# A change to a kernel

A Trainium2 kernel in raw Bass. Each change is traced through the code before it is run; then its result is given, and at the end why.

## The inputs

From the reference program:

~~~python
D_MODEL = 1024
BATCH = 1
SEQ = 256
DEPTH = 2
DEC_BATCH = 8
DEC_SEQ = 4
PAST_LEN = 2048
PAGE_SIZE = 128
N_META = 16
POOL_WINDOWS = (2, 4, 8, 16)
N_POOL_GROUPS = len(POOL_WINDOWS)
POOL_GROUP = D_MODEL // N_POOL_GROUPS
POOL_CTX = max(POOL_WINDOWS) - 1
CONV_WIDTH = 31
CONV_CTX = CONV_WIDTH - 1
D_FF = ((8 * D_MODEL // 3 + 255) // 256) * 256
N_EXPERTS = 8
TOP_K = 2
N_POOL_LAYERS = (DEPTH + 1) // 2
N_CONV_LAYERS = DEPTH // 2
DEEPNORM_ALPHA = float((2 * DEPTH) ** 0.25)
DEEPNORM_BETA = float((8 * DEPTH) ** -0.25)
LN_EPS = 1e-5
kernel_name = "hybrid_pool_conformer_deepnorm_moe_step"
_drawn_inputs = setup_inputs
def setup_inputs(seed: int = 0) -> dict:
    key = jax.random.key(seed)
    ks = jax.random.split(key, 32)
    n = lambda k, shape, s: jax.random.normal(k, shape, jnp.float32) * s
    D, F, E = D_MODEL, D_FF, N_EXPERTS
    NP, NC = N_POOL_LAYERS, N_CONV_LAYERS
    return {
        "x_prompt": n(ks[0], (BATCH, SEQ, D), 1.0),
        "x_sample": n(ks[1], (DEC_BATCH, DEC_SEQ, D), 1.0),
        "state_pool": n(ks[2], (NP, DEC_BATCH, POOL_CTX, D), 1.0),
        "state_conv": n(ks[3], (NC, DEC_BATCH, CONV_CTX, D), 0.5),
        "meta": n(ks[4], (N_META, D), 1.0),
        "pool_w": n(ks[5], (NP, N_POOL_GROUPS, POOL_GROUP, POOL_GROUP), DEEPNORM_BETA * POOL_GROUP ** -0.5),
        "pool_scale": 1.0 + n(ks[6], (NP, D), 0.1),
        "conv_w1": n(ks[7], (NC, D, 2 * D), D ** -0.5),
        "conv_b1": n(ks[8], (NC, 2 * D), 0.02),
        "conv_dw": n(ks[9], (NC, CONV_WIDTH, D), CONV_WIDTH ** -0.5),
        "conv_dw_b": n(ks[10], (NC, D), 0.02),
        "conv_ln_g": 1.0 + n(ks[11], (NC, D), 0.05),
        "conv_ln_b": n(ks[12], (NC, D), 0.02),
        "conv_w2": n(ks[13], (NC, D, D), DEEPNORM_BETA * D ** -0.5),
        "conv_b2": n(ks[14], (NC, D), 0.02),
        "ln_mix_g": 1.0 + n(ks[15], (DEPTH, D), 0.05),
        "ln_mix_b": n(ks[16], (DEPTH, D), 0.02),
        "ln_ffn_g": 1.0 + n(ks[17], (DEPTH, D), 0.05),
        "ln_ffn_b": n(ks[18], (DEPTH, D), 0.02),
        "ffn_w_gate": n(ks[19], (NP, D, F), D ** -0.5),
        "ffn_w_up": n(ks[20], (NP, D, F), D ** -0.5),
        "ffn_w_down": n(ks[21], (NP, F, D), DEEPNORM_BETA * F ** -0.5),
        "moe_router": n(ks[22], (NC, D, E), D ** -0.5),
        "moe_w_gate": n(ks[23], (NC, E, D, F), D ** -0.5),
        "moe_w_up": n(ks[24], (NC, E, D, F), D ** -0.5),
        "moe_w_down": n(ks[25], (NC, E, F, D), DEEPNORM_BETA * F ** -0.5),
    }
def setup_inputs(seed=0):
    import zlib
    import numpy as np
    out = dict(_drawn_inputs(seed))
    spreads = {}
    factors = {'conv_b1': 2.691,
     'conv_dw_b': 3.008,
     'conv_ln_g': 2.682,
     'conv_ln_b': 10.099,
     'conv_b2': 4.054}
    for name, (base, spread) in spreads.items():
        noise = np.random.default_rng([zlib.crc32(name.encode()), seed]).standard_normal(out[name].shape)
        drawn = base * np.exp(spread * noise) if base else spread * noise
        out[name] = __import__('jax').numpy.asarray(drawn.astype(out[name].dtype))
    for name, factor in factors.items():
        out[name] = (out[name] * factor).astype(out[name].dtype)
    return out
~~~

## The kernel

This version passes the check below. Parts that the changes do not touch are left out, as marked.

~~~python
from contextlib import ExitStack
import concourse.bass as bass
from concourse import mybir
F32 = mybir.dt.float32
F32R = mybir.dt.float32r
I32 = mybir.dt.int32
U32 = mybir.dt.uint32
ALU = mybir.AluOpType
ACT = mybir.ActivationFunctionType
AX = mybir.AxisListType
P = 128
RAW = 11
SPLIT = 3
# ... lines 14 to 16 left out
def build_trunk(nc, x_prompt, x_sample, state_pool, state_conv, meta, pool_w, pool_scale, conv_w1,
# ... lines 18 to 21 left out
    D = x_prompt.shape[2]
    KC = D // P
    SEQ = x_prompt.shape[1]
    SB, ST_ = x_sample.shape[:2]
    META = meta.shape[0]
    PCTX = state_pool.shape[2]
    CCTX = state_conv.shape[2]
    TAPS = conv_dw.shape[1]
    F = ffn_w_gate.shape[2]
    E = moe_router.shape[2]
    NPR = META + SEQ
    NS = SB * ST_
    NT = NPR + NS
    NM = SEQ + NS
    ALPHA = float(4) ** 0.25
    HALF = D // 2
    TW = 256
    TR = 2
    NJ = F // TW
    FC = F // P
    IN_ROWS = (P, P, NT - 2 * P)
    OUT_ROWS = (P, P, NM - 2 * P)
    T_DOWN = 2 * NJ
    T_W1 = 3 * NJ
    NW1 = 2 * D // TW
    T_W2 = T_W1 + NW1
# ... lines 48 to 53 stand in the diff
        split_at = ring_at + RAW * 8192
        const_at = split_at + 2 * SPLIT * 8192
        place = [const_at]
        def at(name, shape, dt, offset):
            assert offset % 32 == 0, (name, offset)
            return nc.alloc_sbuf_tensor_at(name, shape, dt, offset=offset)
# ... lines 60 to 67 left out
        w_hi = [at(f"w_hi{i}", [P, 2048], F32R, split_at + 16384 * i) for i in range(SPLIT)]
        w_lo = [at(f"w_lo{i}", [P, 2048], F32R, split_at + 16384 * i + 8192) for i in range(SPLIT)]
        ident = const("ident", [P, P])
        mean_mat = const("mean_mat", [P, P])
        ones = const("ones", [P, P])
        before = const("before", [P, P])
# ... lines 74 to 93 left out
        def area(name, shape, dt, offset):
            n = 4
            for s in shape[1:]:
                n *= s
            assert work + offset + n <= end, (name, work + offset + n - end)
            return at(name, shape, dt, work + offset)
# ... lines 100 to 123 left out
        UP = CCTX + NPR
        UEXT = UP + SB * (CCTX + ST_)
# ... lines 126 to 128 left out
        unat = area("unat", [32, 2, D], F32, A4)
        cacc = area("cacc", [P, KC, NM], F32, A4 + 8192)
# ... lines 131 to 133 left out
        uc_hi = area("uc_hi", [P, NPE, UW], F32R, XB)
        uc_lo = area("uc_lo", [P, NPE, UW], F32R, XB + NPE * UW * 4)
        prod = area("prod", [P, 2, NS, TAPS], F32, 2 * XB)
        dw_lo = area("dw_lo", [P, TAPS, NPE], F32, A4 + 8192 + KC * NM * 4)
        dw_hi = area("dw_hi", [P, TAPS, NPE], F32R, A4 + 8192 + (KC - 1) * NM * 4)
        M0 = XB
        xn_hi = area("xn_hi", [P, 3, D], F32R, M0)
        xn_lo = area("xn_lo", [P, 3, D], F32R, M0 + 12288)
        acc = area("acc", [P, 3, D], F32, M0 + 24576)
        logits_t = area("logits_t", [E, NM], F32, M0 + 24576)
# ... lines 144 to 157 stand in the diff
        sel = area("sel", [P, 3, P], F32R, 8192)
        ps = [ctx.enter_context(nc.psum_tensor(f"bank{i}", [P, 512], F32)) for i in range(8)]
        def sem(name):
            return ctx.enter_context(nc.semaphore(name))
        raw_landed = [sem(f"raw_landed{i}") for i in range(RAW)]
# ... lines 163 to 168 left out
        rows_landed = sem("rows_landed")
# ... lines 170 to 172 left out
        split_ready = sem("split_ready")
        tile_used = sem("tile_used")
        consts_ready = sem("consts_ready")
        ctx_zeroed = sem("ctx_zeroed")
# ... lines 177 to 196 left out
        xlo_done = sem("xlo_done")
        silu_done = sem("silu_done")
        h_done = sem("h_done")
# ... lines 200 to 225 left out
        acc_ready = sem("acc_ready")
        sel_ready = sem("sel_ready")
        rows_gathered = sem("rows_gathered")
        rows_out = sem("rows_out")
        gathered = sem("gathered")
        xg_hi_done = sem("xg_hi_done")
        xg_lo_done = sem("xg_lo_done")
        h_turned = sem("h_turned")
        ht_hi_done = sem("ht_hi_done")
        ht_lo_done = sem("ht_lo_done")
        sel_turned = sem("sel_turned")
        sel_t_done = sem("sel_t_done")
# ... lines 238 to 248 left out
        V_SCALE, V_B1, V_DWB, V_CG, V_CB, V_B2, V_MG, V_MB, V_FG, V_FB, V_DW = (
            0, 8, 24, 32, 40, 48, 56, 72, 88, 96, 104)
        def v(col):
            return vec[:, col:col + 1]
        def wide(t):
# ... lines 254 to 259 stand in the diff
        norms = [
            (lambda c: zT[:, c, :], NT, V_MG, V_MB),
            (lambda c: zT[:, c, :], NT, V_FG, V_FB),
            (lambda c: cacc[:, c, :], NM, V_CG, V_CB),
            (lambda c: zT[:, c, META:NT], NM, V_MG + KC, V_MB + KC),
# ... lines 265 to 271 left out
        T_CONVJ = N_IN
        T_UJ = T_CONVJ + len(CONV_JOBS)
        T_XJ = T_UJ + len(U_JOBS)
        A_IN = 5
        A_CONV = A_IN + len(CONV_JOBS)
        A_U = A_CONV + len(U_JOBS)
        AHEAD = 3
        SCAT = 6 * (E + 1)
        SCATTER_BANKS = (1, 4, 5, 3, 6, 7)
        MEAN_LAG = 2
        KEEP_BUSY = 12
        MEAN_AHEAD = 4
        U_BANKS = (6, 7, 0, 1)
        Z_BEFORE = (0, KC, 2 * KC, 2 * KC)
        DIAGS = [(q, k0, min(k0 + 16, TAPS)) for q in range(Q0, KC) for k0 in (0, 16)]
        POOL_CHUNKS = 5
        ACT_DIAGS = (5,)
        def diag_slot(j):
            return (T_W2 + j) % SPLIT
        block = ctx.enter_context(nc.Block())
        def sampled_windows(engine, c, buffer):
            first = uext[:, c, UP:UP + 1]
            windows = bass.AP(tensor=first.tensor, offset=first.offset,
                              ap=[first.ap[0], [1, SB], [SB, ST_], [SB, TAPS]])
            taps = dw_cols[:, :, c].unsqueeze(1).unsqueeze(1).to_broadcast([P, SB, ST_, TAPS])
            return engine.tensor_tensor(prod[:, buffer].rearrange("p (b t) k -> p b t k", b=SB), windows, taps, ALU.mult)
        @block.sync
        def _(sp):
            def load(t, src, dst):
                if t >= RAW:
                    sp.wait_ge(split_ready, t - RAW + 1)
                elif t == FIRST_BORROWED:
                    sp.wait_ge(z_done, KC)
                sp.dma_start(dst(raw[t % RAW]), src).then_inc(raw_landed[t % RAW], 16)
            def load_vectors():
                rows = [(pool_scale[0:1], 1), (conv_b1[0:1], 2), (conv_dw_b[0:1], 1), (conv_ln_g[0:1], 1),
                        (conv_ln_b[0:1], 1), (conv_b2[0:1], 1), (ln_mix_g, 2), (ln_mix_b, 2),
                        (ln_ffn_g[0:1], 1), (ln_ffn_b[0:1], 1)]
                r0 = 0
                for src, k in rows:
                    sp.dma_start(vrows[r0:r0 + KC * k, 0, :],
                                  src.rearrange("a (c p) -> (a c) p", p=P)).then_inc(vec_landed, 16)
                    r0 += KC * k
                dw_rows = conv_dw[0].rearrange("k (c p) -> (k c) p", p=P)
                for i in range(2):
                    sp.dma_start(vrows[0:124, 1 + i, :], dw_rows[124 * i:124 * i + 124, :]).then_inc(vec_landed, 16)
                sp.dma_start(router[:], moe_router[0].rearrange("(c p) e -> p c e", p=P)).then_inc(router_landed, 16)
            sp.dma_start(xin[META:P, 0, :], x_prompt[0, 0:P - META, :]).then_inc(x_landed[0], 16)
            sp.dma_start(xin[:, 1, :], x_prompt[0, P - META:2 * P - META, :]).then_inc(x_landed[1], 16)
            sp.dma_start(xin[META:META + NS, 2, :], x_sample.rearrange("b t d -> (b t) d")).then_inc(x_landed[2], 16)
            sp.dma_start(poolw[:], pool_w[0].rearrange("g (c p) e -> p g c e", p=P)).then_inc(poolw_landed, 16)
            for i in range(NJ):
                for k, w in ((0, ffn_w_gate), (1, ffn_w_up)):
                    load(2 * i + k, w[0, :, i * TW:(i + 1) * TW].rearrange("(c p) f -> p c f", p=P), wide)
                if i == 0:
                    load_vectors()
            for i in range(NJ):
                load(T_DOWN + i, ffn_w_down[0, i * TW:(i + 1) * TW, :].rearrange("(c p) f -> p c f", p=P), tall)
            for i in range(NW1 // 2):
                for k in range(2):
                    lo = k * D + i * TW
                    load(T_W1 + 2 * i + k, conv_w1[0, :, lo:lo + TW].rearrange("(c p) f -> p c f", p=P), wide)
            sp.wait_ge(jlo_done, NJ)
            for i in range(2):
                sp.dma_start(sconv[0:4 * CCTX, i, :],
                             state_conv[0, 4 * i:4 * i + 4].rearrange("b j d -> (b j) d")).then_inc(sconv_landed, 16)
# ... lines 338 to 355 stand in the diff
                src, dst = expert_tile(e, j) if j < TE else expert_tile(e + 1, j - TE)
                sp.dma_start(dst(raw[t % RAW]), src).then_inc(raw_landed[t % RAW], 16)
            for j in range(AHEAD):
                load_expert(0, 0, j)
            sp.dma_start(new_pool_prompt[0, 0], x_prompt[0, SEQ - PCTX:SEQ, :]).then_inc(stored, 16)
            sp.dma_start(new_pool_sample[0, :, 0:PCTX - ST_, :], state_pool[0, :, ST_:PCTX, :]).then_inc(stored, 16)
            sp.dma_start(new_pool_sample[0, :, PCTX - ST_:PCTX, :], x_sample).then_inc(stored, 16)
            sp.dma_start(new_conv_sample[0, :, 0:CCTX - ST_, :], state_conv[0, :, ST_:CCTX, :]).then_inc(stored, 16)
            sp.wait_ge(evac_a, A_U)
            sp.dma_start(new_conv_prompt[0, 0], unat[0:CCTX, 0, :]).then_inc(u_stored, 16)
            for t in range(ST_):
                sp.dma_start(new_conv_sample[0, :, CCTX - ST_ + t, :],
                             unat[t * SB:(t + 1) * SB, 1, :]).then_inc(u_stored, 16)
            def one_pass(r):
                with sp.Fori(0, E - 1) as e:
                    for j in range(AHEAD, TE + AHEAD):
                        load_expert(r * E + e, e, j)
# ... lines 373 to 381 stand in the diff
                with sp.Fori(1, 3) as r:
# ... lines 383 to 388 stand in the diff
                    sp.dma_start(y_prompt[0, i * P:(i + 1) * P, :], acc[:, i, :]).then_inc(stored, 16)
                else:
                    sp.dma_start(y_sample.rearrange("b t d -> (b t) d"), acc[0:NS, i, :]).then_inc(stored, 16)
            sp.wait_ge(u_stored, 16 * (1 + ST_))
            sp.wait_ge(stored, 16 * (4 + 3))
        @block.gpsimd
        def _(pool):
            pool.memset(ident[:], 0.0).then_inc(pool_step, 1)
            pool.wait_ge(pool_step, 1)
            pool.affine_select(out=ident[:], in_=ident[:], compare_op=ALU.not_equal, fill=1.0, base=0,
                               pattern=[[-1, P]], channel_multiplier=1).then_inc(consts_ready, 1)
            pool.memset(mean_mat[:], 1.0 / D).then_inc(consts_ready, 1)
# ... lines 401 to 415 left out
            for step in plan:
                j = int(step[1])
                if step[0] == "d":
                    q, k0, k1 = DIAGS[j]
                    if j < SPLIT:
                        pool.wait_ge(tile_used, T_W2 + j - SPLIT + 1)
                    else:
                        pool.wait_ge(diag_used, j - SPLIT + 1)
                    out = w_lo[diag_slot(j)][:, 0:(k1 - k0) * P].rearrange("p (k m) -> p k m", m=P)
                    pool.tensor_tensor(out, ident[:].unsqueeze(1).to_broadcast([P, k1 - k0, P]),
                                       dw_lo[:, k0:k1, q - Q0:q - Q0 + 1].to_broadcast([P, k1 - k0, P]),
                                       ALU.mult).then_inc(diag_lo_done, 1)
                else:
                    if j == 0:
                        pool.wait_ge(u_done, KC)
                        pool.wait_ge(tile_used, T_W2)
# ... lines 432 to 438 left out
            pool.memset(sel_t[:].bitcast(F32), 0.0).then_inc(nothing_ready, 1)
# ... lines 440 to 442 left out
        def _(act):
# ... lines 444 to 446 left out
            def hi(t, n=None):
                if n is None:
                    act.wait_ge(raw_landed[t % RAW], 16 * (t // RAW + 1))
                    if t >= SPLIT:
                        act.wait_ge(tile_used, t - SPLIT + 1)
                else:
                    act.wait_ge(raw_landed[t % RAW], n * (16 * TE // RAW) + 16 * (t // RAW + 1))
                    act.wait_ge(tile_used, n * TE + (t - SPLIT + 1))
                act.copy(w_hi[t % SPLIT][:], raw[t % RAW][:]).then_inc(hi_ready, 1)
            n_evac = 0
            for job, (i, half) in enumerate(IN_JOBS):
                c0 = half * 4
                src = ps[job % 8][:, :].rearrange("p (c n) -> p c n", c=4)
# ... lines 460 to 465 left out
                elif half == 1 and i in (0, 1):
                    act.wait_ge(turned, job + 1)
                    act.copy(pext[:, c0:c0 + 4, PCTX + P * i:PCTX + P * (i + 1)], src).then_inc(evac_a, 1)
# ... lines 469 to 516 left out
            for i in range(NJ):
                hi(2 * i + 2)
                hi(2 * i + 3)
                act.wait_ge(tile_used, 2 * i + 1)
                for s in range(2):
                    q = 2 * i + s
                    if q >= 2:
                        act.wait_ge(h_done, q - 1)
                    act.activation(sg[s][:], ps[2 * (q % 4)][:, 0:NT], ACT.Silu).then_inc(silu_done, 1)
            for i in range(-1, NJ):
                if i >= 0:
                    hi(T_DOWN + i + 2)
                if i + 1 < NJ:
                    act.wait_ge(h_done, 2 * (i + 2))
                    if i >= 1:
                        act.wait_ge(tile_used, T_DOWN + i)
                    act.copy(h_hi[(i + 1) % 2][:], h[:, 2 * i + 2:2 * i + 4, :]).then_inc(jhi_done, 1)
            norm(1, ACT.Sigmoid)
            for k, (i, half) in enumerate(CONV_JOBS):
                act.wait_ge(turned, T_CONVJ + k + 1)
                src = ps[2 + k][:, :].rearrange("p (c n) -> p c n", c=4)
# ... lines 538 to 543 left out
            def diag_hi(j):
                q, k0, k1 = DIAGS[j]
                if j < SPLIT:
                    act.wait_ge(tile_used, T_W2 + j - SPLIT + 1)
                else:
                    act.wait_ge(diag_used, j - SPLIT + 1)
# ... lines 550 to 557 left out
            for i in range(NW1 // 2):
# ... lines 559 to 564 left out
                act.wait_ge(tile_used, T_W1 + 2 * i + 2)
# ... lines 566 to 571 left out
            def uc_split(c):
                act.wait_ge(u_done, Q0 + c + 1)
                act.copy(uc_hi[:, c, :], uext[:, Q0 + c, META:META + UW]).then_inc(uc_hi_done, 1)
# ... lines 575 to 603 left out
            for k, (i, half) in enumerate(X_JOBS):
# ... lines 605 to 608 left out
                cols = slice(half * HALF, (half + 1) * HALF)
                act.copy(xn_hi[0:n, i, cols], ps[(3 + k) % 8][0:n, :]).then_inc(xhi_done, 1)
            act.wait_ge(gap_ready, 1)
            act.activation(prob[:, :, 1:2], prob[:, :, 0:1], ACT.Exp).then_inc(exp_done, 1)
            preload(ACT.Silu)
            for k, (i, half) in enumerate(X_JOBS):
                n = OUT_ROWS[i]
                act.wait_ge(xlo_done, 3 * KC + k + 1)
                act.mul(acc[0:n, i, half * HALF:(half + 1) * HALF], ps[(3 + k) % 8][0:n, :],
                        ALPHA).then_inc(acc_ready, 1)
            act.wait_ge(u_stored, 16 * (1 + ST_))
            def xg_evac(g):
# ... lines 621 to 662 stand in the diff
            def one_pass(r):
                rows_evac(r * E)
                xg_evac(r * E)
                with act.Fori(0, E - 1) as e:
                    one_expert(r, e, False)
# ... lines 668 to 670 left out
            largest = act.value_load(most_i[0:1, 0:1], min_val=0, max_val=NM)
            with act.If(largest > P):
                with act.Fori(1, 3) as r:
                    for j in range(AHEAD):
                        hi(T_MOE + j, r * E)
# ... lines 676 to 681 left out
        def _(pe):
# ... lines 683 to 745 left out
            def feature_block(banks, n, t, blocks, x_base=None):
                wh, wl = wide(w_hi[t % SPLIT]), wide(w_lo[t % SPLIT])
                for c in range(KC):
                    if x_base is not None:
                        pe.wait_ge(xlo_done, x_base + c + 1)
                    for bank, s in zip(banks, blocks):
                        cols = slice(s * P, (s + 1) * P)
# ... lines 753 to 757 left out
            for i in range(NJ):
                for kind in range(2):
                    t = 2 * i + kind
                    pe.wait_ge(split_ready, t + 1)
                    if t == 0:
                        last = feature_block((ps[0], ps[2]), NT, t, (0, 1), x_base=0)
                    for s in range(2 if t else 0):
                        q = 2 * i + s
                        if q >= 4:
                            pe.wait_ge(h_done, q - 3)
# ... lines 768 to 770 left out
            for i in range(NJ):
# ... lines 772 to 774 left out
                wh, wl = tall(w_hi[t % SPLIT]), tall(w_lo[t % SPLIT])
                for s in range(TR):
                    for c in range(KC):
                        cols = slice(c * P, (c + 1) * P)
# ... lines 779 to 782 left out
                        if i == NJ - 1 and s == TR - 1:
                            if c < KC - 1:
                                last.then_inc(down_done, 1)
                            else:
                                last.then_inc(tile_used, 1)
                            if c >= MEAN_LAG:
                                mean_part(1, [c - MEAN_LAG])
                if i < NJ - 1:
                    last.then_inc(tile_used, 1)
# ... lines 792 to 801 left out
            for i in range(NW1 // 2):
                for kind in range(2):
                    t = T_W1 + 2 * i + kind
                    pe.wait_ge(split_ready, t + 1)
# ... lines 806 to 812 left out
                    last.then_inc(tile_used, 1)
            pe.wait_ge(u_done, KC)
            for k, (part, half) in enumerate(U_JOBS):
                dst = ps[U_BANKS[k]]
                for c in range(4):
                    f = 4 * half + c
                    src = uext[:, f, UP - CCTX:UP] if part == 0 else uext[:, f, UP + CCTX * SB:UEXT]
# ... lines 820 to 822 left out
            for j, (q, k0, k1) in enumerate(DIAGS):
# ... lines 824 to 827 left out
                for k in range(k0, k1):
                    cols = slice((k - k0) * P, (k - k0 + 1) * P)
# ... lines 830 to 835 left out
            for i in range(NW2):
                t = T_W2 + i
                pe.wait_ge(split_ready, t + 1)
# ... lines 839 to 841 left out
                last.then_inc(tile_used, 1)
# ... lines 843 to 875 left out
            last.then_inc(counted, 1)
            def gather_rows(g):
                pe.wait_ge(sel_ready, g + 1)
                for i in range(3):
                    if i == 2:
# ... lines 881 to 887 stand in the diff
            def gather_turn(g):
                for half in range(2):
# ... lines 890 to 896 stand in the diff
                for k in range(6):
                    i, half = k // 2, k % 2
                    n = OUT_ROWS[i]
                    for m, y in enumerate((yy_hi, yy_lo)):
                        last = pe.matmul(ps[SCATTER_BANKS[k]][0:n, :], sel_t[:, P * i:P * i + n],
                                         y[:, half * HALF:(half + 1) * HALF], start=(m == 0), stop=(m == 1))
                    last.then_inc(spread, 1)
# ... lines 904 to 944 stand in the diff
                    if j >= 1:
                        turn_h(j - 1)
                    if j == 1:
                        pe.wait_ge(summed, scattered + 3)
                        for i in range(3):
                            m = OUT_ROWS[i]
                            turned = pe.transpose(ps[5][:, P * i:P * i + m], sel[0:m, i, :].bitcast(F32),
                                                ident[0:m, 0:m])
# ... lines 953 to 975 stand in the diff
                with pe.Fori(0, E - 1) as e:
                    one_expert(r, e, False)
                one_expert(r, E - 1, True)
                scatter((r * E + E) * 2 + r + 1)
            pe.wait_ge(acc_ready, 1)
# ... lines 981 to 983 left out
            largest = pe.value_load(most_i[0:1, 0:1], min_val=0, max_val=NM)
# ... lines 985 to 988 left out
        def _(dve):
# ... lines 990 to 994 left out
            def lo(t, n=None):
                dve.wait_ge(hi_ready, t + 1 if n is None else n * TE + (t + 1))
                dve.tensor_tensor(w_lo[t % SPLIT][:], raw[t % RAW][:], w_hi[t % SPLIT][:],
                                  ALU.subtract).then_inc(split_ready, 1)
            for job, (i, half) in enumerate(IN_JOBS):
                src = ps[job % 8][:, :].rearrange("p (c n) -> p c n", c=4)
                if half == 0 and i in (0, 1):
                    dve.wait_ge(turned, job + 1)
                    dve.tensor_copy(pext[:, 0:4, PCTX + P * i:PCTX + P * (i + 1)], src).then_inc(evac_v, 1)
# ... lines 1004 to 1013 left out
            def residual(chunks):
                for c in chunks:
                    dve.wait_ge(pooled, c + 1)
                    dve.scalar_tensor_tensor(out=zT[:, c, :], in0=ps[c][:, 0:NT], scalar=v(V_SCALE + c),
                                             in1=zT[:, c, :], op0=ALU.mult, op1=ALU.add).then_inc(z_done, 1)
# ... lines 1019 to 1052 left out
            def norm(L):
# ... lines 1054 to 1061 left out
                for c in range(KC):
                    dve.tensor_tensor(z(c), z(c), ps[0][:, 0:n], ALU.subtract).then_inc(xc_done, 1)
# ... lines 1064 to 1077 left out
                for c in range(KC):
                    dve.scalar_tensor_tensor(out=z(c), in0=z(c), scalar=v(g + c), in1=rs[:, 0:n],
                                             op0=ALU.mult, op1=ALU.mult).then_inc(yg_done, 1)
# ... lines 1081 to 1123 left out
            def convolve(pair, count):
                for _ in range(count):
                    for q in (2 * pair, 2 * pair + 1):
                        k = taps_done[q]
                        out, src = cacc[:, q, 0:SEQ], uext[:, q, META + k:META + k + SEQ]
# ... lines 1129 to 1137 left out
            for i in range(NW1 // 2):
# ... lines 1139 to 1145 left out
                for s in range(2):
                    q = 2 * i + s
                    dve.wait_ge(sig_done, q + 1)
                    src = ps[2 * (q % 4)]
# ... lines 1150 to 1160 left out
            def sum_windows(c):
                if c < POOL_CHUNKS:
                    dve.wait_ge(prod_done, c + 1)
                    dve.tensor_reduce(cacc[:, c, SEQ:NM], prod[:, 0], AX.X, ALU.add).then_inc(prod_used, 1)
# ... lines 1165 to 1185 left out
            for i in range(NW2):
                lo(T_W2 + 2 + i)
                dve.wait_ge(tile_used, T_W2 + i + 1)
                for s in range(2):
                    q = 2 * i + s
                    dve.wait_ge(scaled, KC + q + 1)
                    dve.tensor_tensor(zT[:, q, META:NT], zT[:, q, META:NT], ps[q][:, 0:NM], ALU.add).then_inc(z_done, 1)
# ... lines 1193 to 1195 left out
            dve.tensor_copy(logits_t[:], ps[0][0:E, 0:NM]).then_inc(logits_out, 1)
# ... lines 1197 to 1207 left out
            dve.tensor_tensor(prob[:, :, 0:1], top_v[:, :, 1:2], top_v[:, :, 0:1], ALU.subtract).then_inc(gap_ready, 1)
# ... lines 1209 to 1217 left out
            def rows_low(k):
# ... lines 1219 to 1223 left out
                cols = slice(half * HALF, (half + 1) * HALF)
                dve.tensor_tensor(xn_lo[0:n, i, cols], ps[(3 + k) % 8][0:n, :], xn_hi[0:n, i, cols],
                                  ALU.subtract).then_inc(xlo_done, 1)
# ... lines 1227 to 1235 left out
            def select(e):
                for i in range(3):
                    last = dve.tensor_scalar(sel[:, i, :], slot_no[:], slot_of[:, i, bass.ds(e, 1)], None, ALU.is_equal)
                last.then_inc(sel_ready, 1)
# ... lines 1240 to 1259 left out
            def add_scattered(col, done, halves):
                for k in halves:
                    i, half = k // 2, k % 2
                    n = OUT_ROWS[i]
                    cols = slice(half * HALF, (half + 1) * HALF)
                    dve.wait_ge(spread, done + (k + 1))
                    dve.scalar_tensor_tensor(out=acc[0:n, i, cols], in0=ps[SCATTER_BANKS[k]][0:n, :],
                                             scalar=gate[0:n, i, bass.ds(col, 1)], in1=acc[0:n, i, cols],
                                             op0=ALU.mult, op1=ALU.add).then_inc(summed, 1)
            def xg_low(g):
# ... lines 1270 to 1309 stand in the diff
                    dve.tensor_tensor(yy_lo[:, cols], ps[6 + k][:, :], yy_hi[:, cols],
                                      ALU.subtract).then_inc(yy_lo_done, 1)
            def one_pass(r):
                with dve.Fori(0, E - 1) as e:
                    one_expert(r, e, False)
                one_expert(r, E - 1, True)
                dve.wait_ge(summed, r * SCAT + 6 * E)
                for i in range(3):
# ... lines 1318 to 1320 left out
                    for k in range(2):
                        dve.bn_stats(stats[0:n, i, k, :], acc[0:n, i, k * HALF:(k + 1) * HALF]).then_inc(fin_half, 1)
# ... lines 1323 to 1325 left out
            dve.wait_ge(acc_ready, 6)
# ... lines 1327 to 1329 left out
            with dve.If(largest > P):
                with dve.Fori(1, 3) as r:
                    dve.wait_ge(gathered, r * (2 * E))
                    dve.wait_ge(sel_turned, r * E)
                    dve.tensor_scalar(slot_of[:, :, 0:E], slot_of[:, :, 0:E], float(P), None,
                                      ALU.subtract).then_inc(slots_moved, 1)
# ... lines 1336 to 1345 left out
            dve.wait_ge(rows_landed, 32)
            dve.wait_ge(fin_stats, 3)
            for i in range(3):
                n = OUT_ROWS[i]
                dve.scalar_tensor_tensor(out=acc[0:n, i, :], in0=acc[0:n, i, :], scalar=mv[0:n, i, 0:1],
                                         in1=g_row[0:n, :], op0=ALU.subtract, op1=ALU.mult).then_inc(fin_g, 1)
# ... lines 1352 to 1354 left out
                dve.scalar_tensor_tensor(out=acc[0:n, i, :], in0=acc[0:n, i, :], scalar=std3[0:n, i:i + 1],
                                         in1=b_row[0:n, :], op0=ALU.mult, op1=ALU.add).then_inc(fin_out, 1)
# ... lines 1357 to 1378 left out
~~~

## The check

Each version is built for the chip and then run in the instruction-level simulator with its race detector on. The run must end, and the outputs must be finite and agree with the reference within bounds. A version can fail by a data race, a semaphore race, a deadlock, NaN or inf, wrong values, a read of memory that it has not written, or a refusal by the build. The simulator fills memory that was never written with NaN and refuses most reads of bytes that still belong to an earlier tile.

## Change 1, to the kernel above

~~~diff
--- before.py
+++ after.py
@@ -48,6 +48,8 @@
     NW2 = D // TW
     T_MOE = T_W2 + NW2
     TE = 3 * NJ
+    NB = NJ // 2 + 1
+    BW = 2 * TW
     assert TE % RAW == 0 and TE % SPLIT == 0
     with ExitStack() as ctx:
         ring_at = 16512
@@ -144,14 +146,14 @@
         M1 = M0 + 36864
         xg_hi = area("xg_hi", [P, KC, P], F32R, M1)
         xg_lo = area("xg_lo", [P, KC, P], F32R, M1 + 4096)
-        hn = area("hn", [P, TW], F32, M1 + 8192)
+        hn = area("hn", [P, BW], F32, M1 + 8192)
         stats = area("stats", [P, 3, 2, 6], F32, M1 + 8192)
-        sgn = area("sgn", [P, TW], F32, M1 + 9216)
-        ht_hi = area("ht_hi", [P, TR, P], F32R, M1 + 10240)
-        ht_lo = area("ht_lo", [P, TR, P], F32R, M1 + 11264)
-        sel_t = area("sel_t", [P, NM], F32R, M1 + 12288)
-        g_row = area("g_row", [P, D], F32, M1 + 13440)
-        b_row = area("b_row", [P, D], F32, M1 + 17536)
+        sgn = area("sgn", [P, BW], F32, M1 + 10240)
+        ht_hi = area("ht_hi", [P, 2 * TR, P], F32R, M1 + 12288)
+        ht_lo = area("ht_lo", [P, 2 * TR, P], F32R, M1 + 14336)
+        sel_t = area("sel_t", [P, NM], F32R, M1 + 16384)
+        g_row = area("g_row", [P, D], F32, M1)
+        b_row = area("b_row", [P, D], F32, M1 + 4096)
         yy_hi = area("yy_hi", [P, D], F32R, 0)
         yy_lo = area("yy_lo", [P, D], F32R, 4096)
         xg_rows = area("xg_rows", [P, D], F32, 0)
@@ -254,6 +256,15 @@
             return t[:, :].rearrange("p (k f) -> p k f", k=KC)
         def tall(t):
             return t[:, :].rearrange("p (k f) -> p k f", k=TR)
+        def quad(t):
+            return t[:, :].rearrange("p (k f) -> p k f", k=KC // 2)
+        FIRST = [0] + [6 * b - 2 for b in range(1, NB)]
+        def halves(b):
+            return 2 if b < NB - 1 else 1
+        def gate_end(b):
+            return FIRST[b] + halves(b) - 1
+        def up_end(b):
+            return FIRST[b] + 2 * halves(b) - 1
         pext_s = pext[:, :, PCTX + NPR:PEXT].rearrange("p c (b j) -> p c b j", b=SB)
         uext_s = uext[:, :, UP:UEXT].rearrange("p c (j b) -> p c b j", b=SB)
         dw_cols = vec[:, V_DW:V_DW + KC * TAPS].rearrange("p (k c) -> p k c", c=KC)
@@ -338,18 +349,19 @@
             for i in range(NW2):
                 load(T_W2 + i, conv_w2[0, :, i * TW:(i + 1) * TW].rearrange("(c p) f -> p c f", p=P), wide)
             def expert_tile(e, j):
-                if j < 2:
-                    kind, i = j, 0
-                elif j == TE - 1:
-                    kind, i = 2, NJ - 1
-                else:
-                    kind, i = (j + 1) % 3, (j + 1) // 3
-                    i -= kind == 2
-                if kind == 2:
-                    src = moe_w_down[0].rearrange("e (j r) f -> (e j) r f", r=TW)[bass.ds(e * NJ + i, 1)]
-                    return src.rearrange("o (c p) f -> p (o c) f", p=P), tall
-                w = (moe_w_gate, moe_w_up)[kind]
-                return w[0, bass.ds(e, 1), :, i * TW:(i + 1) * TW].rearrange("o (c p) f -> p (o c) f", p=P), wide
+                b = max(k for k in range(NB) if FIRST[k] <= j)
+                at_tile = j - FIRST[b]
+                if at_tile < 2 * halves(b):
+                    w = (moe_w_gate, moe_w_up)[at_tile // halves(b)]
+                    if b == NB - 1:
+                        src, r0, rows, view = w, 0, D, wide
+                    else:
+                        src, r0, rows, view = w, at_tile % 2 * HALF, HALF, quad
+                    cols = slice(b * BW, min((b + 1) * BW, F))
+                    return src[0, bass.ds(e, 1), r0:r0 + rows, cols].rearrange("o (c p) f -> p (o c) f", p=P), view
+                i = 2 * (b - 1) + at_tile - 2 * halves(b)
+                src = moe_w_down[0].rearrange("e (j r) f -> (e j) r f", r=TW)[bass.ds(e * NJ + i, 1)]
+                return src.rearrange("o (c p) f -> p (o c) f", p=P), tall
             def load_expert(n, e, j):
                 t = T_MOE + j
                 sp.wait_ge(split_ready, n * TE + (t - RAW + 1))
@@ -373,9 +385,6 @@
                 for j in range(AHEAD, TE):
                     load_expert(r * E + (E - 1), E - 1, j)
             one_pass(0)
-            sp.wait_ge(acc_ready, 6)
-            sp.dma_start(g_row[:], ln_ffn_g[1, :].partition_broadcast(P)).then_inc(rows_landed, 16)
-            sp.dma_start(b_row[:], ln_ffn_b[1, :].partition_broadcast(P)).then_inc(rows_landed, 16)
             sp.wait_ge(flag_ready, 1)
             largest = sp.value_load(most_i[0:1, 0:1], min_val=0, max_val=NM)
             with sp.If(largest > P):
@@ -383,6 +392,10 @@
                     for j in range(AHEAD):
                         load_expert(r * E, 0, j)
                     one_pass(r)
+                sp.wait_ge(h_done, FC + 3 * E * NB)
+            sp.wait_ge(h_done, FC + E * NB)
+            sp.dma_start(g_row[:], ln_ffn_g[1, :].partition_broadcast(P)).then_inc(rows_landed, 16)
+            sp.dma_start(b_row[:], ln_ffn_b[1, :].partition_broadcast(P)).then_inc(rows_landed, 16)
             for i in range(3):
                 sp.wait_ge(fin_out, i + 1)
                 if i < 2:
@@ -621,42 +634,55 @@
                 for k in range(2):
                     act.wait_ge(gathered, 2 * g + (k + 1))
                     act.copy(xg_hi[:, 4 * k:4 * k + 4, :],
-                             ps[1 + 2 * k][:, :].rearrange("p (c n) -> p c n", c=4)).then_inc(xg_hi_done, 1)
+                             ps[2 * k][:, :].rearrange("p (c n) -> p c n", c=4)).then_inc(xg_hi_done, 1)
             def rows_evac(g):
                 act.wait_ge(rows_gathered, g + 1)
                 for k in range(2):
-                    act.copy(xg_rows[:, k * HALF:(k + 1) * HALF], ps[1 + 2 * k][:, :]).then_inc(rows_out, 1)
+                    act.copy(xg_rows[:, k * HALF:(k + 1) * HALF], ps[2 * k][:, :]).then_inc(rows_out, 1)
             def one_expert(r, e, last):
                 n = r * E + e
                 t0 = n * TE
-                def silu(j, gate_tile):
-                    act.wait_ge(tile_used, t0 + (T_MOE + gate_tile + 1))
-                    act.wait_ge(h_done, n * NJ + (FC + j))
-                    act.activation(sgn[:], ps[j % 2][:, 0:TW], ACT.Silu).then_inc(silu_done, 1)
+                def silu(j):
+                    w = halves(j) * TW
+                    act.wait_ge(tile_used, t0 + (T_MOE + gate_end(j) + 1))
+                    act.wait_ge(h_done, n * NB + (FC + j))
+                    act.activation(sgn[:, 0:w], ps[j % 2][:, 0:w], ACT.Silu).then_inc(silu_done, 1)
                 def turn_evac(j):
-                    act.wait_ge(h_turned, n * NJ + (j + 1))
-                    act.copy(ht_hi[:], ps[4 + j % 2][:, 0:TR * P].rearrange("p (c n) -> p c n", c=TR))\
+                    k = halves(j) * TR
+                    act.wait_ge(h_turned, n * NB + (j + 1))
+                    act.copy(ht_hi[:, 0:k, :], ps[4 + j % 2][:, 0:k * P].rearrange("p (c n) -> p c n", c=k))\
                         .then_inc(ht_hi_done, 1)
                 hi(T_MOE + 3, n)
-                silu(0, 0)
-                for j in range(1, NJ):
-                    g = 3 * j - 1
-                    hi(T_MOE + g + 2, n)
-                    turn_evac(j - 1)
-                    if j == 1:
-                        act.wait_ge(sel_turned, n + 1)
-                        act.copy(sel_t[:], ps[5][:, 0:NM]).then_inc(sel_t_done, 1)
-                    hi(T_MOE + g + 3, n)
-                    silu(j, g)
-                    if not last or j < NJ - 1:
-                        hi(T_MOE + g + 4, n)
-                if not last:
-                    rows_evac(n + 1)
-                turn_evac(NJ - 1)
-                if not last:
-                    xg_evac(n + 1)
-                    hi(T_MOE + TE + 1, n)
-                    hi(T_MOE + TE + 2, n)
+                hi(T_MOE + 4, n)
+                silu(0)
+                hi(T_MOE + 5, n)
+                for j in range(1, NB):
+                    g = T_MOE + FIRST[j]
+                    hi(g + 2, n)
+                    if j < NB - 1:
+                        hi(g + 3, n)
+                        hi(g + 4, n)
+                        turn_evac(j - 1)
+                        if j == 1:
+                            act.wait_ge(sel_turned, n + 1)
+                            act.copy(sel_t[:], ps[5][:, 0:NM]).then_inc(sel_t_done, 1)
+                        silu(j)
+                        hi(g + 5, n)
+                        hi(g + 6, n)
+                        hi(g + 7, n)
+                    else:
+                        turn_evac(j - 1)
+                        hi(g + 3, n)
+                        silu(j)
+                        hi(g + 4, n)
+                        if not last:
+                            hi(g + 5, n)
+                            rows_evac(n + 1)
+                        turn_evac(j)
+                        if not last:
+                            hi(g + 6, n)
+                            xg_evac(n + 1)
+                            hi(g + 7, n)
                 act.wait_ge(tile_used, t0 + (T_MOE + TE))
                 for k in range(2):
                     act.copy(yy_hi[:, k * HALF:(k + 1) * HALF], ps[6 + k][:, :]).then_inc(yy_hi_done, 1)
@@ -881,7 +907,7 @@
                         pe.wait_ge(xlo_done, 3 * KC + 6)
                     for m, x in enumerate((xn_hi, xn_lo)):
                         for half in range(2):
-                            last = pe.matmul(ps[1 + 2 * half][:, :], sel[:, i, :],
+                            last = pe.matmul(ps[2 * half][:, :], sel[:, i, :],
                                              x[:, i, half * HALF:(half + 1) * HALF],
                                              start=(i == 0 and m == 0), stop=(i == 2 and m == 1))
                 last.then_inc(rows_gathered, 1)
@@ -890,7 +916,7 @@
                     pe.wait_ge(rows_out, 2 * g + 2)
                     for c in range(4):
                         f = (4 * half + c) * P
-                        last = pe.transpose(ps[1 + 2 * half][:, c * P:(c + 1) * P], xg_rows[:, f:f + P], ident[:])
+                        last = pe.transpose(ps[2 * half][:, c * P:(c + 1) * P], xg_rows[:, f:f + P], ident[:])
                     last.then_inc(gathered, 1)
             def scatter(y_count):
                 pe.wait_ge(yy_lo_done, y_count)
@@ -904,41 +930,48 @@
             def one_expert(r, e, last):
                 n = r * E + e
                 scattered = r * SCAT + e * 6
-                def rows_block(bank, j, t):
-                    pe.wait_ge(split_ready, n * TE + (t + 1))
-                    wh, wl = wide(w_hi[t % SPLIT]), wide(w_lo[t % SPLIT])
-                    for c in range(KC):
-                        for k, (x, w) in enumerate(((xg_hi, wh), (xg_hi, wl), (xg_lo, wh))):
-                            last = pe.matmul(bank[:, 0:TW], x[:, c, :], w[:, c, :],
-                                             start=(c == 0 and k == 0), stop=(c == KC - 1 and k == 2))
-                    last.then_inc(tile_used, 1)
+                def rows_block(bank, j, g):
+                    w = halves(j) * TW
+                    for half in range(halves(j)):
+                        t = T_MOE + g + half
+                        pe.wait_ge(split_ready, n * TE + (t + 1))
+                        view, chunks = (quad, KC // 2) if halves(j) == 2 else (wide, KC)
+                        wh, wl = view(w_hi[t % SPLIT]), view(w_lo[t % SPLIT])
+                        for c in range(chunks):
+                            f = half * chunks + c
+                            for k, (x, m) in enumerate(((xg_hi, wh), (xg_hi, wl), (xg_lo, wh))):
+                                done = pe.matmul(bank[:, 0:w], x[:, f, :], m[:, c, :],
+                                                 start=(f == 0 and k == 0), stop=(f == KC - 1 and k == 2))
+                        done.then_inc(tile_used, 1)
                 def turn_h(j):
-                    pe.wait_ge(h_done, n * NJ + (FC + j + 1))
+                    pe.wait_ge(h_done, n * NB + (FC + j + 1))
                     if j >= 2:
-                        pe.wait_ge(ht_lo_done, n * NJ + (j - 1))
-                    for s in range(TR):
-                        last = pe.transpose(ps[4 + j % 2][:, s * P:(s + 1) * P], hn[:, s * P:(s + 1) * P], ident[:])
-                    last.then_inc(h_turned, 1)
-                def down(j, t):
-                    pe.wait_ge(split_ready, n * TE + (t + 1))
-                    pe.wait_ge(ht_lo_done, n * NJ + (j + 1))
-                    wh, wl = tall(w_hi[t % SPLIT]), tall(w_lo[t % SPLIT])
-                    for s in range(TR):
-                        for half in range(2):
-                            cols = slice(half * HALF, (half + 1) * HALF)
-                            for k, (x, w) in enumerate(((ht_hi, wh), (ht_hi, wl), (ht_lo, wh))):
-                                last = pe.matmul(ps[6 + half][:, :], x[:, s, :], w[:, s, cols],
-                                                 start=(j == 0 and s == 0 and k == 0),
-                                                 stop=(j == NJ - 1 and s == TR - 1 and k == 2))
-                    last.then_inc(tile_used, 1)
-                for j in range(NJ):
-                    g = T_MOE + (3 * j - 1 if j else 0)
+                        pe.wait_ge(ht_lo_done, n * NB + (j - 1))
+                    for s in range(halves(j) * TR):
+                        done = pe.transpose(ps[4 + j % 2][:, s * P:(s + 1) * P], hn[:, s * P:(s + 1) * P], ident[:])
+                    done.then_inc(h_turned, 1)
+                def down(j, g):
+                    pe.wait_ge(ht_lo_done, n * NB + (j + 1))
+                    for i in range(halves(j)):
+                        t = T_MOE + g + i
+                        pe.wait_ge(split_ready, n * TE + (t + 1))
+                        wh, wl = tall(w_hi[t % SPLIT]), tall(w_lo[t % SPLIT])
+                        for s in range(TR):
+                            for half in range(2):
+                                cols = slice(half * HALF, (half + 1) * HALF)
+                                for k, (x, w) in enumerate(((ht_hi, wh), (ht_hi, wl), (ht_lo, wh))):
+                                    done = pe.matmul(ps[6 + half][:, :], x[:, i * TR + s, :], w[:, s, cols],
+                                                     start=(j == 0 and i == 0 and s == 0 and k == 0),
+                                                     stop=(j == NB - 1 and s == TR - 1 and k == 2))
+                        done.then_inc(tile_used, 1)
+                for j in range(NB):
+                    g = FIRST[j]
                     if j == 0:
                         pe.wait_ge(acc_ready, 6)
                         pe.wait_ge(xg_lo_done, n * 2 + 2)
                     if j == 1:
                         pe.wait_ge(summed, scattered + 1)
-                    pe.wait_ge(silu_done, n * NJ + (FC + max(0, j - 1)))
+                    pe.wait_ge(silu_done, n * NB + (FC + max(0, j - 1)))
                     rows_block(ps[j % 2], j, g)
                     if j == 1:
                         pe.wait_ge(summed, scattered + 2)
@@ -953,23 +986,23 @@
                         turned.then_inc(sel_turned, 1)
                     if j == 2:
                         pe.wait_ge(sel_t_done, n + 1)
-                    pe.wait_ge(h_done, n * NJ + (FC + max(0, j - 1)))
+                    pe.wait_ge(h_done, n * NB + (FC + max(0, j - 1)))
                     if j == 1:
                         pe.wait_ge(summed, scattered + 4)
-                    rows_block(ps[2 + j % 2], j, g + 1)
+                    rows_block(ps[2 + j % 2], j, g + halves(j))
                     if j == 1:
                         pe.wait_ge(summed, scattered + 6)
                     if j == 0:
                         pe.wait_ge(nothing_ready, 2)
                         scatter(n * 2 + r + 1)
                     else:
-                        if j == NJ - 1 and not last:
+                        if j == NB - 1 and not last:
                             gather_rows(n + 1)
-                        down(j - 1, g + 2)
-                turn_h(NJ - 1)
+                        down(j - 1, g + 2 * halves(j))
+                turn_h(NB - 1)
                 if not last:
                     gather_turn(n + 1)
-                down(NJ - 1, T_MOE + TE - 1)
+                down(NB - 1, TE - 1)
             def one_pass(r):
                 gather_rows(r * E)
                 gather_turn(r * E)
@@ -1270,40 +1303,54 @@
                 for k in range(2):
                     dve.wait_ge(xg_hi_done, 2 * g + (k + 1))
                     dve.tensor_tensor(xg_lo[:, 4 * k:4 * k + 4, :],
-                                      ps[1 + 2 * k][:, :].rearrange("p (c n) -> p c n", c=4),
+                                      ps[2 * k][:, :].rearrange("p (c n) -> p c n", c=4),
                                       xg_hi[:, 4 * k:4 * k + 4, :], ALU.subtract).then_inc(xg_lo_done, 1)
             def one_expert(r, e, last):
                 n = r * E + e
-                def mult(j, up_tile):
-                    dve.wait_ge(silu_done, n * NJ + (FC + j + 1))
-                    dve.wait_ge(tile_used, n * TE + (T_MOE + up_tile + 1))
-                    dve.tensor_tensor(hn[:], sgn[:], ps[2 + j % 2][:, 0:TW], ALU.mult).then_inc(h_done, 1)
+                def mult(j):
+                    w = halves(j) * TW
+                    dve.wait_ge(silu_done, n * NB + (FC + j + 1))
+                    dve.wait_ge(tile_used, n * TE + (T_MOE + up_end(j) + 1))
+                    dve.tensor_tensor(hn[:, 0:w], sgn[:, 0:w], ps[2 + j % 2][:, 0:w], ALU.mult).then_inc(h_done, 1)
                 def turn_low(j):
-                    dve.wait_ge(ht_hi_done, n * NJ + (j + 1))
-                    dve.tensor_tensor(ht_lo[:], ps[4 + j % 2][:, 0:TR * P].rearrange("p (c n) -> p c n", c=TR),
-                                      ht_hi[:], ALU.subtract).then_inc(ht_lo_done, 1)
+                    k = halves(j) * TR
+                    dve.wait_ge(ht_hi_done, n * NB + (j + 1))
+                    dve.tensor_tensor(ht_lo[:, 0:k, :], ps[4 + j % 2][:, 0:k * P].rearrange("p (c n) -> p c n", c=k),
+                                      ht_hi[:, 0:k, :], ALU.subtract).then_inc(ht_lo_done, 1)
                 lo(T_MOE + 3, n)
-                mult(0, 1)
-                dve.wait_ge(h_done, n * NJ + (FC + 1))
+                lo(T_MOE + 4, n)
+                lo(T_MOE + 5, n)
+                mult(0)
+                dve.wait_ge(h_done, n * NB + (FC + 1))
                 add_scattered(e, r * SCAT + e * 6, range(4))
-                for j in range(1, NJ):
-                    g = 3 * j - 1
-                    lo(T_MOE + g + 2, n)
+                for j in range(1, NB):
+                    g = T_MOE + FIRST[j]
+                    lo(g + 2, n)
                     if j == 1:
                         add_scattered(e, r * SCAT + e * 6, range(4, 6))
-                    turn_low(j - 1)
-                    lo(T_MOE + g + 3, n)
-                    mult(j, g + 1)
-                    if not last or j < NJ - 1:
-                        lo(T_MOE + g + 4, n)
-                    if j == 2 and not last:
-                        dve.wait_ge(sel_turned, n + 1)
-                        select(e + 1)
-                turn_low(NJ - 1)
-                if not last:
-                    xg_low(n + 1)
-                    lo(T_MOE + TE + 1, n)
-                    lo(T_MOE + TE + 2, n)
+                    if j < NB - 1:
+                        lo(g + 3, n)
+                        lo(g + 4, n)
+                        turn_low(j - 1)
+                        lo(g + 5, n)
+                        lo(g + 6, n)
+                        mult(j)
+                        lo(g + 7, n)
+                        if j == 2 and not last:
+                            dve.wait_ge(sel_turned, n + 1)
+                            select(e + 1)
+                    else:
+                        turn_low(j - 1)
+                        lo(g + 3, n)
+                        lo(g + 4, n)
+                        mult(j)
+                        if not last:
+                            lo(g + 5, n)
+                        turn_low(j)
+                        if not last:
+                            lo(g + 6, n)
+                            xg_low(n + 1)
+                            lo(g + 7, n)
                 for k in range(2):
                     dve.wait_ge(yy_hi_done, n * 2 + (k + 1))
                     cols = slice(k * HALF, (k + 1) * HALF)
~~~

### Trace

**Step 1. The diff, in order.**
- Constants: `NB = NJ // 2 + 1`, `BW = 2 * TW`.
- SBUF: `hn` doubles in place; `sgn`, `ht_hi`, `ht_lo` double and move. `sel_t` moves to M1+16384. `g_row` and `b_row` move onto `xg_hi` and `xg_lo`.
- Helpers `quad`, `FIRST`, `halves`, `gate_end`, `up_end`.
- sync: `expert_tile` order and shapes. The `g_row`/`b_row` DMAs move after the passes, behind `h_done`.
- ACT: gather evacuation reads `ps[2 * k]` instead of `ps[1 + 2 * k]`. Order of `hi`, `silu`, `turn_evac`.
- PE: `gather_rows` and `gather_turn` write banks 0 and 2 instead of 1 and 3. Wider `rows_block`, `turn_h`, `down`.
- DVE: `xg_low` reads banks 0 and 2. `mult`, `turn_low` and the `lo` order change.

**Step 2. Numbers.** F = 2816, so NJ = 11, FC = 22, TE = 33, NB = 6, BW = 512. T_DOWN = 22, T_W1 = 33, T_W2 = 41, T_MOE = 45. `FIRST` = 0, 4, 10, 16, 22, 28, and `halves` is 2 except for block 5.

**Step 3. Does `expert_tile` cover all 33 tiles?**
- Block 0: gate 0,1 and up 2,3.
- Block 1: gate 4,5, up 6,7, down rows i = 0,1 at tiles 8,9.
- Block 5: gate 28, up 29, then tiles 30, 31, 32 give i = 2·4 + (2,3,4) − 2 = 8, 9, 10.

A quad tile is 4×512 = 2048 elements, and the last wide tile is 8×256, columns 2560 to 2816. PE consumes in the same order. The addressing is right.

**Step 4. Space.** `hn` 8192–10240, `sgn` –12288, `ht_hi` –14336, `ht_lo` –16384, `sel_t` –17536 (288·4 = 1152), all relative to M1. The old extent reached 21632, so it shrinks. `sel_t` is zeroed by Pool in the bytes that `g_row` used to own. Whether an earlier buffer lives there is decided in left-out lines.

**Step 5. Operands.** `rows_block` writes 512 fp32 columns, one full bank. `turn_h` writes 4·128 = 512 columns, also one bank. The Trainium skill, "PSUM — Partial Sum Buffer", gives 512 fp32 as the bank limit, so both fit. Start flags: `f == 0 and k == 0`, and in `down` the first of j, i, s, k. Stop falls at j = 5, s = 1, k = 2, where only i = 0 exists. Each group opens once.

**Step 6. Does the three-slot ring stall?**
- ACT splits 3, 4, silu0, 5; then 6, 7, 8, evac0, sel_t, silu1, 9, 10, 11. `hi(8)` needs tile 5 used, which is gate work of block 1 and needs only splits 4 and 5. DVE makes those before `mult(0)`. Tile 9 needs `hi(9)` after silu1, which needs tile 5 used and `mult(0)`.
- Block 2: `hi(14)` needs tile 11 used. `lo(11)` follows `mult(1)`, which needs tile 7 used.
- Block 5: `hi(33)` needs tile 30 used. PE reaches `down(4)` after `turn_h(4)` and `gather_rows(n+1)`. `turn_low(4)` and `lo(30)` are already issued. Then `turn_h(5)` needs `mult(5)`, after `lo(32)`. `hi(35)` needs tile 32 used, and `down(5)` needs only split 32.

Tiles 3 to 35 are each split once, or to 32 for the last expert. No cycle appears.

**Step 7. Buffer reuse.** May `mult(j)` overwrite `hn` under `turn_h(j-1)`? `turn_low(j-1)` precedes it and waits `ht_hi_done`, which follows `h_turned`. May `turn_evac(j-1)` overwrite `ht_hi` under `down(j-2)`? For j = 2, `hi(12)` waits tile 9 used. For `turn_evac(5)`, `turn_h(5)` comes after `down(4)` on PE, and the Trainium skill, "TensorE: Matmul & The Clock Gate", says matmuls complete in program order. `sgn` is held by `h_done` ≥ n·6 + 22 + j.

**Step 8. Gather banks between experts.** Block 5 uses banks 1 and 3, so the gather for n+1 goes to 0 and 2, last read by silu(4) and `mult(4)`. `turn_h(4)` has waited `h_done` ≥ n·6 + 27 before `gather_rows(n + 1)`, which covers both. The next gate write to bank 0 waits `xg_lo_done` ≥ 2(n+1)+2. Between experts the move is ordered.

**Step 9. `g_row` over `xg_hi`.** The DMA waits `h_done` ≥ 22 + 48 = 70. The last `mult(5)` waited for up tile 29, the last reader of `xg_hi` and `xg_lo`. With extra passes the inner wait is 22 + 144 = 166. Ordered.

**Step 10. The first gather of all: who held banks 0 and 2 before it?** The X jobs turn rows into `ps[(3 + k) % 8]`: k = 0..5 gives banks 3, 4, 5, 6, 7, 0. ACT reads them twice, the second time in
`act.mul(acc[...], ps[(3 + k) % 8][0:n, :], ALPHA).then_inc(acc_ready, 1)`.
Job k = 5 reads bank 0 and makes `acc_ready` 6.

PE prints `pe.wait_ge(acc_ready, 1)` ahead of the first pass. A value of 1 means only k = 0, bank 3, has been released. That suited the old gather into banks 1 and 3. The new `gather_rows(0)` writes `ps[0]` at i = 0, m = 0, half = 0 with start set.

**Step 11. Does another wait cover bank 0?**
- `pe.wait_ge(sel_ready, g + 1)` waits for DVE's first select. The printed `dve.wait_ge(acc_ready, 6)` stands later, after the `one_pass` definition; the first select call is in left-out lines, apparently before it.
- `pe.wait_ge(xlo_done, 3 * KC + 6)` is met only at i == 2, after the i = 0 and i = 1 matmuls have written bank 0. It also covers the DVE subtraction for k = 5, which reads bank 0 too, but not ACT's k = 5 multiply. ACT's k = 5 multiply itself waits for that same count, so it can run no earlier than the moment PE is released.
- `pe.wait_ge(acc_ready, 6)` sits in `one_expert` at j == 0, after both gathers. It protected the gate block's bank 0 and comes too late here.
- `rows_out` in `gather_turn` comes after the writes too.

Lines 981 to 983 are left out, but a wait for 6 there would leave the printed wait for 1 without purpose. So PE's write of bank 0 is unordered with ACT's k = 5 read, and possibly with DVE's `xn_lo` read. The PSUM page of the Trainium skill says such an access pair on one bank is not arbitrated and returns wrong data.

**Step 12. Weighing.** The tile order, ring, flags and late `g_row` load hold. The fault is the first gather into bank 0 while the last X job's rows are still to be read from it. It is met before any expert runs. Wrong `xn_lo` or `acc` rows would follow, but the race detector is expected to report the unordered PE write and ACT or DVE read of bank 0 first. The remaining doubt is a hidden wait, plus the early use of the bytes under `sel_t`. Forecast: a data race.

Verdict before the run: it fails with a data race (chance of passing: 7 in 100).

### Result

The version failed with a data race.

~~~text
PsumBankConflict: PSUM bank conflict (core 0): PE WRITE(bank0) and the earlier DVE READ(bank0) both use PSUM bank 0, partitions 0-31, and nothing orders them: the earlier instruction is DVE instruction #439 and engine PE is only synchronized with DVE instructions through #437.
Prior Instruction I-9244 : DVE TensorTensor wait:S[ctx_zeroed]>=4 out=[dt.float32r@xn_lo_118_set+2560:[[3072, 32], [1, 512]]] in=[dt.float32@bank0_set:[[512, 32], [1, 512]], dt.float32r@xn_hi_117_set+2560:[[3072, 32], [1, 512]]] op=AluOpType.subtract  update:S[xlo_done]++1
Current Instruction I-5750 :  PE Matmult wait:S[sel_ready]>=1 out=[dt.float32@bank0_set:[[512, 128], [1, 512]]] in=[dt.float32r@xn_hi_117_set:[[3072, 128], [1, 512]], dt.float32r@sel_134_set:[[384, 128], [1, 128]]] start_tensor_calc=True stop_tensor_calc=False tile_size=(128, 128) tile_position=(0, 0) 
~~~

## Trying a fix

Steps 10 and 11 found this fault. Instruction I-5750 is the first matmul of `gather_rows(0)`, released by `sel_ready` 1, and I-9244 is the k = 5 `xn_lo` subtraction reading bank 0. PE is synchronized only through DVE #437, before #439. A wait for `acc_ready` 6 must precede the gather.

~~~diff
--- before.py
+++ after.py
@@ -1005,4 +1005,5 @@
                 down(NB - 1, TE - 1)
             def one_pass(r):
+                pe.wait_ge(acc_ready, 6)
                 gather_rows(r * E)
                 gather_turn(r * E)
~~~

`acc_ready` 6 follows ACT's bank 0 multiply, which itself waited for the DVE subtraction, so both readers finish before the gather writes. No deadlock is expected: the old gather already needed that subtraction before its i = 2 matmuls, and ACT's multiply needs no gather. In later passes the count is already reached. The remaining risks are an earlier tenant of the moved `sel_t` bytes and an unseen reader of bank 2. A pass is likely. Chance of passing: 82 in 100.

The patched version failed with a data race.

~~~text
PsumBankConflict: PSUM bank conflict (core 0): DVE READ(bank2) and the earlier PE WRITE(bank2) both use PSUM bank 2, partitions 0-31, and nothing orders them: the earlier instruction is PE instruction #2799 and engine DVE is only synchronized with PE instructions through #2787. Two engines may not access one 2048-byte PSUM bank within the same 32-partition quadrant at the same time, reads included and whether or not their bytes overlap (here partitions 0-127 on PE and 0-127 on DVE): the bank is one single-ported RAM per partition and the hardware does not arbitrate. On trn2 the NEFF runs to completion and NRT reports TRAINIUM_NC_ERROR_TYPE_PSUM_COLLISION (NRT_EXEC_COMPLETED_WITH_ERR, code 1004), a colliding read can return corrupted data and a colliding Activation or DVE write is mostly dropped; measured for every pairing of a PE write, an Activation read or write and a DVE read or write in one block, clean across quadrants and across banks. Order the two with a semaphore wait, or put them on different banks. (neuron-cc's scheduler fences such pairs, in a pass concourse does not run;
~~~

### A second try, on top of the first

The bank 0 conflict is gone, and the same slip now shows on bank 2, which the first try did not cover. PE instruction #2799 wrote bank 2; DVE is ordered after PE only through #2787. The distance is 12, and `gather_rows` issues 3 row groups × 2 parts × 2 halves = 12 matmuls, the last into `ps[2 * half]` = bank 2. The write is therefore likely that matmul of `gather_rows(0)`, and #2787 likely the one that signals `counted`, with the DVE reader in left-out lines. The old first gather used banks 1 and 3, free there. A repair must keep every pass's first gather on 1 and 3 and move only the gathers between experts. Defaults of 1 also serve left-out calls of `xg_low`. No semaphore of an unseen reader must be guessed.

~~~diff
--- before.py
+++ after.py
@@ -631,13 +631,13 @@
                         ALPHA).then_inc(acc_ready, 1)
             act.wait_ge(u_stored, 16 * (1 + ST_))
-            def xg_evac(g):
+            def xg_evac(g, b0=1):
                 for k in range(2):
                     act.wait_ge(gathered, 2 * g + (k + 1))
                     act.copy(xg_hi[:, 4 * k:4 * k + 4, :],
-                             ps[2 * k][:, :].rearrange("p (c n) -> p c n", c=4)).then_inc(xg_hi_done, 1)
-            def rows_evac(g):
+                             ps[b0 + 2 * k][:, :].rearrange("p (c n) -> p c n", c=4)).then_inc(xg_hi_done, 1)
+            def rows_evac(g, b0=1):
                 act.wait_ge(rows_gathered, g + 1)
                 for k in range(2):
-                    act.copy(xg_rows[:, k * HALF:(k + 1) * HALF], ps[2 * k][:, :]).then_inc(rows_out, 1)
+                    act.copy(xg_rows[:, k * HALF:(k + 1) * HALF], ps[b0 + 2 * k][:, :]).then_inc(rows_out, 1)
             def one_expert(r, e, last):
                 n = r * E + e
@@ -678,9 +678,9 @@
                         if not last:
                             hi(g + 5, n)
-                            rows_evac(n + 1)
+                            rows_evac(n + 1, 0)
                         turn_evac(j)
                         if not last:
                             hi(g + 6, n)
-                            xg_evac(n + 1)
+                            xg_evac(n + 1, 0)
                             hi(g + 7, n)
                 act.wait_ge(tile_used, t0 + (T_MOE + TE))
@@ -901,5 +901,5 @@
                 last = pe.matmul(ps[2][:, 0:E], ones[0:n, :], taken[0:n, k, :], start=(k == 0), stop=(k == 2))
             last.then_inc(counted, 1)
-            def gather_rows(g):
+            def gather_rows(g, b0=1):
                 pe.wait_ge(sel_ready, g + 1)
                 for i in range(3):
@@ -908,14 +908,14 @@
                     for m, x in enumerate((xn_hi, xn_lo)):
                         for half in range(2):
-                            last = pe.matmul(ps[2 * half][:, :], sel[:, i, :],
+                            last = pe.matmul(ps[b0 + 2 * half][:, :], sel[:, i, :],
                                              x[:, i, half * HALF:(half + 1) * HALF],
                                              start=(i == 0 and m == 0), stop=(i == 2 and m == 1))
                 last.then_inc(rows_gathered, 1)
-            def gather_turn(g):
+            def gather_turn(g, b0=1):
                 for half in range(2):
                     pe.wait_ge(rows_out, 2 * g + 2)
                     for c in range(4):
                         f = (4 * half + c) * P
-                        last = pe.transpose(ps[2 * half][:, c * P:(c + 1) * P], xg_rows[:, f:f + P], ident[:])
+                        last = pe.transpose(ps[b0 + 2 * half][:, c * P:(c + 1) * P], xg_rows[:, f:f + P], ident[:])
                     last.then_inc(gathered, 1)
             def scatter(y_count):
@@ -998,12 +998,11 @@
                     else:
                         if j == NB - 1 and not last:
-                            gather_rows(n + 1)
+                            gather_rows(n + 1, 0)
                         down(j - 1, g + 2 * halves(j))
                 turn_h(NB - 1)
                 if not last:
-                    gather_turn(n + 1)
+                    gather_turn(n + 1, 0)
                 down(NB - 1, TE - 1)
             def one_pass(r):
-                pe.wait_ge(acc_ready, 6)
                 gather_rows(r * E)
                 gather_turn(r * E)
@@ -1301,9 +1300,9 @@
                                              scalar=gate[0:n, i, bass.ds(col, 1)], in1=acc[0:n, i, cols],
                                              op0=ALU.mult, op1=ALU.add).then_inc(summed, 1)
-            def xg_low(g):
+            def xg_low(g, b0=1):
                 for k in range(2):
                     dve.wait_ge(xg_hi_done, 2 * g + (k + 1))
                     dve.tensor_tensor(xg_lo[:, 4 * k:4 * k + 4, :],
-                                      ps[2 * k][:, :].rearrange("p (c n) -> p c n", c=4),
+                                      ps[b0 + 2 * k][:, :].rearrange("p (c n) -> p c n", c=4),
                                       xg_hi[:, 4 * k:4 * k + 4, :], ALU.subtract).then_inc(xg_lo_done, 1)
             def one_expert(r, e, last):
@@ -1351,5 +1350,5 @@
                         if not last:
                             lo(g + 6, n)
-                            xg_low(n + 1)
+                            xg_low(n + 1, 0)
                             lo(g + 7, n)
                 for k in range(2):
~~~

The first gather returns to banks 1 and 3, where `acc_ready` 1 sufficed before, so the wait of the first try is dropped. `xg_lo_done` 2 and `acc_ready` 6 then precede the first gate, up and scatter writes. Between experts banks 0 and 2 remain, ordered by `h_done`. All three engines must agree on the banks, and left-out calls take the default. The moved `sel_t` bytes remain the chief doubt. Chance of passing: 84 in 100.

The patched version passed the check.

The run passed in the simulator and was not run on a chip. It confirms the banks, not the guess at left-out lines about the bank 2 reader, the `counted` matmul and the calls of `xg_low`. The patch cures both conflicts and gives up the bank move for each pass's first gather. "A repair must keep every pass's first gather on 1 and 3" is false: waits for all readers of banks 0 and 2 before `gather_rows(r * E)` would also do. "A wait for `acc_ready` 6 must precede the gather" in the first try does not hold once that gather leaves bank 0: the patch that passed has no such wait before the gather.

## Why change 1 failed

Two faults share one rule, stated in the message and in the Trainium skill's "PSUM — Partial Sum Buffer": two engines on one bank and quadrant need an order, reads included. The version before the change had that order for its first gather in banks 1 and 3: `acc_ready` >= 1 frees bank 3, and for bank 1, which no X job uses, `sel_ready` >= 1 comes after DVE's last read.

The second fault, on bank 2, ran the other way round: PE's write came first and a DVE read of that bank followed with no order between them. A DVE reader set before the gather in the dataflow can still come after it in time, and then it may find the gather's data. A wait on that reader's completion, or on something ordered after it, or another bank, closes this; `acc_ready` >= 6 did not order it. That the reader is an earlier count or index result is likely, since its line is left out.

A chip would be exposed: it does not arbitrate, and overlap gives wrong data and PSUM_COLLISION. Whether the two overlap in time there is not run.

The trace in hindsight. The forecast was right. Steps 10 and 11 decided it. Step 10 asks who held banks 0 and 2 but answers for bank 0 alone, since no X job uses bank 2; the first try showed that bank 2 had an unordered DVE reader as well.

Step 6 is false in "`down(5)` needs only split 32": it also waits `ht_lo_done` >= n·6 + 6. `turn_low(5)` supplies that after `lo(33)`, whose `hi(33)` needs its load landed and tile 30 used, which PE does before `down(5)`, so there is still no cycle. For the last expert `lo(33)` is not issued.

The same step says tile 5 "needs only splits 4 and 5", which is false too: at `j == 1` PE first waits `summed` >= scattered + 1, which DVE supplies in `add_scattered` after `mult(0)` and after the scatter at `j == 0`; neither needs `hi(8)`, so this adds no cycle.

Step 11 guessed that the first select precedes `dve.wait_ge(acc_ready, 6)` and that lines 981 to 983 hide no wait for 6 ahead of the gather; the first message settles both. Step 4's doubt about the bytes under `sel_t` stays unsettled by the failing runs, but the patched version keeps that placement and passed the simulator.

To carry over. When a change moves a PSUM producer to other banks, find the last reads and writes of each new bank before the first trip of the loop, on every other engine, and check that a wait ahead of the first write covers them; a wait fitted to the old bank, placed later in the sequence, or covering one of two new banks does not.
